# A change to a kernel

A Trainium2 kernel in raw Bass. Each change is traced through the code before it is run; then its result is given, and at the end why.

## The inputs

From the reference program:

~~~python
D_MODEL = 1024
BATCH = 1
SEQ = 256
DEPTH = 2
N_EVEN = (DEPTH + 1) // 2
N_ODD = DEPTH // 2
DIFF_HEADS = 4
DIFF_QK_DIM = 64
DIFF_V_DIM = 2 * DIFF_QK_DIM
ATTN_Q_BLOCK = 128
MOBA_HEADS = 4
MOBA_HEAD_DIM = 128
MOBA_BLOCK = 256
MOBA_TOPK = 3
MOBA_Q_CHUNK = 64
DIFF_QK_W = DIFF_HEADS * 2 * DIFF_QK_DIM
DIFF_V_W = DIFF_HEADS * DIFF_V_DIM
MOBA_W = MOBA_HEADS * MOBA_HEAD_DIM
HY_IN_W = 2 * DIFF_QK_W + DIFF_V_W + 3 * MOBA_W
HY_MIX_W = DIFF_V_W + MOBA_W
GLA_HEADS = 4
GLA_K_W = D_MODEL // 2
GLA_V_W = D_MODEL
GLA_DK = GLA_K_W // GLA_HEADS
GLA_DV = GLA_V_W // GLA_HEADS
GLA_GATE_RANK = 16
GLA_GATE_NORM = 16.0
GLA_CHUNK = 64
GLA_IN_W = 2 * GLA_K_W + 2 * GLA_V_W + GLA_GATE_RANK
D_FF = 4 * D_MODEL
ROPE_THETA = 10000.0
LN_EPS = 1e-5
RMS_EPS = 1e-5
DEEPNORM_ALPHA = (2 * DEPTH) ** 0.25
DEEPNORM_BETA = (8 * DEPTH) ** -0.25
N_MIXERS = 2
N_ATTN_LAYERS = (DEPTH + 1) // 2
N_POOL_LAYERS = DEPTH // 2
GRID_W = 64
EPS = 1e-6
HEAD_DIM = 64
N_KV_HEADS = 4
def setup_inputs(seed=0):
    out = dict(first_inputs(seed))
    for name, value in second_inputs(seed + 1).items():
        if name != "x":
            out[name + "_2"] = value
    return out
def setup_inputs(seed=0):
    import zlib
    import numpy as np
    out = dict(_drawn_inputs(seed))
    spreads = {}
    factors = {'diff_subln': 8.0,
     'gla_b_gate': 8.0,
     'gla_norm': 8.0,
     'attn_norm_2': 3.687,
     'attn_q_gain_2': 8.0,
     'attn_k_gain_2': 7.687,
     'xattn_norm_2': 7.551,
     'mem_norm_2': 5.282,
     'ffn_conv_b_2': 2.941}
    for name, (base, spread) in spreads.items():
        noise = np.random.default_rng([zlib.crc32(name.encode()), seed]).standard_normal(out[name].shape)
        drawn = base * np.exp(spread * noise) if base else spread * noise
        out[name] = jnp.asarray(drawn.astype(out[name].dtype))
    for name, factor in factors.items():
        out[name] = (out[name] * factor).astype(out[name].dtype)
    return out
~~~

## The kernel

This version passes the check below. Parts that the changes do not touch are left out, as marked.

~~~python
from contextlib import ExitStack
import numpy as np
import concourse.bass as bass
from concourse import mybir
from concourse.alu_op_type import AluOpType as ALU
ACT = mybir.ActivationFunctionType
AX = mybir.AxisListType.X
F32 = mybir.dt.float32
F32R = mybir.dt.float32r
BF16 = mybir.dt.bfloat16
U8 = mybir.dt.uint8
P = 128
# ... lines 13 to 121 left out
def build(nc, d):
    st, S = plan()
    out = d["out"]
    with ExitStack() as ctx:
# ... lines 126 to 218 left out
        def halves(b):
            return [pall[:, b:b + 2, k * T:(k + 1) * T] for k in range(2)]
        def tr_bank(t, half, base=0, pairs=None):
# ... lines 222 to 266 left out
        blk_odd = sem("blk_odd")
# ... lines 268 to 345 left out
        HY_PAIRS = []
        for t in range(TT):
            HY_PAIRS += [("diff", t, h) for h in range(4)] + [("moba", t, j) for j in range(2)]
        QK_PAIRS = [("gqa", t, j) for t in range(TT) for j in range(4)]
        XA_PAIRS = [("x", t, j) for j in range(2) for t in range(TT)]
        Q_HY, Q_QK = 0, len(HY_PAIRS)
# ... lines 352 to 555 left out
        def _(act):
# ... lines 557 to 586 left out
            def copy_low(stage, j, dst, bank, scale=1.0):
                act.wait_ge(slab_used, stage.s0 + j + 1)
                nc.scalar.activation(dst, halves(bank)[1], ACT.Copy, scale=scale).then_inc(q_low, 1)
# ... lines 590 to 592 left out
            def splits(stage, a, b):
                for j in range(a, b):
                    split(stage.s0 + j + LOOKAHEAD)
# ... lines 596 to 605 left out
            def mem_prep(l):
                if l:
                    act.wait_ge(slab_used, st["fillF"].s0 + 2)
                for half in range(2):
                    act.wait_ge(mem_normed, 2 * l + half + 1)
                    part = slice(4 * half, 4 * half + 4)
                    nc.scalar.activation(mT[:, part, 0, :], mem[l][:, part, :], ACT.Copy).then_inc(mem_hi, 1)
# ... lines 613 to 638 left out
            def blocks(base, fills, bank=4, fs=None):
                for f in fs or range(0, len(fills), 2):
# ... lines 641 to 650 left out
                    ins.then_inc(blk_odd if f % 2 else blk_even, 1)
            def softmax(pairs, q0, beside=None, before=None):
                def copy_pT(q):
                    kind, t, j = pairs[q - q0]
                    if kind != "diff":
                        return
                    w = width(kind, t)
                    act.wait_ge(pT_ready, q + 1)
                    if q >= 2:
                        act.wait_ge(pv_done, q - 1)
                    nc.scalar.activation(ar(HY_PT, 2, CH)[:, q % 2, 0:w], ps[ring(kind) + q % 2][:, 0:w], ACT.Copy).then_inc(wT_copied, 1)
                for q, (kind, t, j) in enumerate(pairs, q0):
                    w = width(kind, t)
                    pa, pt = pbuf(kind)
                    c = cols(kind, j)
                    act.wait_ge(nb_ready, q + 1)
                    if q >= 2:
                        act.wait_ge(pT_ready, q - 1)
                    for u in range(2):
                        sc = score_bank(kind, (q - q0) % ring(kind), w)
                        ins = nc.scalar.activation(ar(pa, 2, 2, T)[:, q % 2, u, 0:w], sc[:, u, :], ACT.Exp,
                                                   bias=nb[:, t, c + u:c + u + 1], accum_out=rs[:, t, c + u:c + u + 1])
                    ins.then_inc(exp_done, 1)
                    if before:
                        before(q - q0)
                    if q > q0:
                        copy_pT(q - 1)
                    if beside:
                        beside(q - q0)
            def ffn(name, base):
# ... lines 681 to 683 left out
                def group(g, i=None):
                    up = s0 + 2 * g - 1 if g else s0
                    act.wait_ge(slab_used, at(i, TURN, up + 1))
                    nc.scalar.activation(r[:, g % 2].rearrange("p (a t) -> p a t", t=T), halves(2 * (g % 2))[1], ACT.Copy).then_inc(up_low, 1)
# ... lines 688 to 704 left out
            def conv(name, l, base, cbase):
# ... lines 706 to 717 left out
                def group(g, i=None):
# ... lines 719 to 725 left out
                    nc.scalar.activation(u[:, 0], halves(0)[1], ACT.Copy).then_inc(up_low, 1)
# ... lines 727 to 734 left out
                    nc.scalar.activation(u[:, 1], halves(2)[1], ACT.Copy).then_inc(up_low, 1)
                    mid(1, cv[:, g % 2], FT2 + 2 * g, 2 * g + 1, i)
                    split(up + 1 + LOOKAHEAD, i, 12)
                    if g == CV_GROUPS - 1:
                        act.wait_ge(tail_sq, l + 1)
                        nc.scalar.activation(hh[:, g % 2, 0, :], h[:, g % 2, 0:T], ACT.Copy).then_inc(tail_hi, 1)
                        act.wait_ge(hid_sq, base + g + 1)
                        nc.scalar.activation(hh[:, g % 2, 1, :], h[:, g % 2, T:2 * T], ACT.Copy).then_inc(hid_hi, 1)
                    else:
                        act.wait_ge(hid_sq, at(i, 4, base + g + 1))
                        nc.scalar.activation(hh[:, g % 2, :, :].rearrange("p k t -> p (k t)"), h[:, g % 2, :], ACT.Copy).then_inc(hid_hi, 1)
                    if 0 < g < CV_GROUPS - 1:
                        split(up + 2 + LOOKAHEAD, i, 12)
                group(0)
                n = (CV_GROUPS - 1) // 4
                with act.Fori(0, n) as i:
                    for g in range(1, 5):
                        group(g, i)
                for g in range(1 + 4 * n, CV_GROUPS):
                    group(g)
                splits(stage, 3 * CV_GROUPS - 2, 3 * CV_GROUPS)
            def x_hi(q):
                act.wait_ge(xt_loaded[q], 16)
                nc.scalar.activation(xh[:, 2 * q:2 * q + 2, :], x_in[:, 2 * q:2 * q + 2, :], ACT.Copy).then_inc(xh_done, 1)
            def quarter_split(q):
                part = slice(q * CH, (q + 1) * CH)
                act.wait_ge(raw_loaded[0] if q == 3 else quarter_loaded[q], 16)
                nc.scalar.activation(wh[:, 0, part], raw[:, 0, part], ACT.Copy).then_inc(wh_ready if q == 3 else quarter_hi, 1)
            def half_split(h):
                part = slice(h * SLAB // 2, (h + 1) * SLAB // 2)
                act.wait_ge(raw_loaded[1] if h else half_loaded, 16)
                nc.scalar.activation(wh[:, 1, part], raw[:, 1, part], ACT.Copy).then_inc(wh_ready if h else half_hi, 1)
            for half in range(2):
                x_hi(half)
                quarter_split(2 * half)
                quarter_split(2 * half + 1)
            for half in range(2):
                x_hi(2 + half)
                half_split(half)
            nc.scalar.dma_start(ident, d["c_table"][:, C_IDENT:C_IDENT + P]).then_inc(ident_loaded, 16)
            nc.scalar.dma_start(con[:, C_MASK:C_ROPE_D], d["c_table"][:, C_MASK:C_ROPE_D]).then_inc(con_loaded, 16)
            split(2)
            nc.scalar.dma_start(con[:, C_ROPE_D:C_ALL], d["c_table"][:, C_ROPE_D:C_ALL]).then_inc(rope_loaded, 16)
            g = st["hy_in"]
            nat = ar(A_NAT, TT, 3072)
            def copy_nat(c, ts=range(TT)):
                copy_a(g, (c, 2 * c), lambda t: nat[:, t, c * CH:(c + 1) * CH], base=4 if c == 5 else 0,
                       scale={0: SCALE["diff"], 2: SCALE["moba"]}.get(c, 1.0), ts=ts)
            for c in range(5):
                splits(g, 2 * c, 2 * c + 2)
                if c == 4:
                    act.wait_ge(mem_sent, 1)
                    nc.scalar.activation(rrow[:, :], ps[4][:, 0:T], ACT.Copy).then_inc(mem_rows, 1)
                copy_nat(c)
                if c == 3:
                    mem_gain(0, 0)
                    mem_gain(0, 1)
                if c == 2:
                    rms_stats(mem_nat, nat_loaded, lambda t: 16, junk=pall[:, 4:8, :].rearrange("p (t a) n -> p t (a n)", a=2))
            act.wait_ge(lam_sum, 1)
            nc.scalar.activation(lam[:, 0:2], lam[:, 2:4], ACT.Exp).then_inc(lam_exp, 1)
# ... lines 796 to 802 stand in the diff
                nc.scalar.activation(ar(HY_SQ, TT, CH)[:, t, :], ps[out_bank("diff", t, 0)][:, :], ACT.Square).then_inc(sq_done, 1)
            def block_heads(heads):
                act.wait_ge(moba_sums, 1)
                act.wait_ge(pv_done, Q_HY + 6)
                for h in heads:
                    ins = nc.scalar.activation(xn[:, 0, CH + h * P:CH + (h + 1) * P], ps[out_bank("moba", 0, 0)][:, h * P:(h + 1) * P], ACT.Copy,
                                               scale=rr[:, 0, 8 + h:9 + h])
                if h == 3:
                    ins.then_inc(moba_free, 1)
            def beside_hy(k):
                if k == 6:
# ... lines 814 to 820 stand in the diff
            prep("hy_out", ts=(1,))
            splits(st["hy_out"], 1, 4)
            splits(st["fillA"], 0, 1)
            prep("ffn0")
            fill_out("A")
            ffn("ffn0", 0)
            ln_squares(0)
            prep("gla", ts=(0,))
            splits(st["ffn0"], 2 * SQ_GROUPS - 1, 2 * SQ_GROUPS)
            prep("gla", ts=(1,))
            fill_out("B")
            splits(st["fillB"], 0, 1)
            g = st["gla"]
            splits(g, 0, 1)
            act.wait_ge(slab_used, g.s0 + 1)
            for r in (0, 64):
                ins = nc.scalar.activation(hlow[r:r + 32, :], bank2(2)[r:r + 32, 1, :], ACT.Copy)
            ins.then_inc(bank_free, 1)
            def qk_copy(j):
                splits(g, 1 + j, 2 + j)
                copy_low(g, 1 + j, qk[:, 2 * j:2 * j + 2, :], 2 * (j % 2), P ** -0.5 if j < 2 else 1.0)
            qk_copy(0)
            for t in range(TT):
                act.wait_ge(z_ready, t + 1)
                step(nc.scalar.activation(gTmp[:, t, :], ps[4 + t][:, :], ACT.Abs))
                step(nc.scalar.activation(gTmp[:, t, :], gTmp[:, t, :], ACT.Exp, scale=-1.0))
                nc.scalar.activation(gTmp[:, t, :], gTmp[:, t, :], ACT.Ln, bias=1.0).then_inc(ln_done, 1)
            for j in (1, 2):
                qk_copy(j)
            act.wait_ge(kv_stored, 16 * 2)
            for t in range(TT):
                act.wait_ge(b_ready, t + 1)
                nc.scalar.activation(ar(GL_B, 4, T)[:, :, t * P:(t + 1) * P], bank4(6 + t), ACT.Copy).then_inc(b_copied, 1)
            qk_copy(3)
            def exps(lv):
                act.wait_ge(d_ready, lv)
                E = gE[:, lv % 2]
                if lv <= len(LEVELS):
                    nc.scalar.activation(E, E, ACT.Exp).then_inc(e_ready, 1)
                else:
                    nc.scalar.activation(E[:, :, 0:P], E[:, :, 0:P], ACT.Exp)
                    nc.scalar.activation(E[:, :, P:T], ar(GL_B, 4, T)[:, :, P:T], ACT.Exp).then_inc(e_ready, 1)
            exps(1)
            for k in range(8):
                splits(g, 5 + k, 6 + k)
                if k < 7:
                    exps(k + 2)
                if k % 2:
                    c = k // 2
                    copy_a(g, (c, 5 + 2 * c), lambda t: ar(A_NAT, TT, 2048)[:, t, c * CH:(c + 1) * CH])
            for t in range(TT):
                rv = ar(A_NAT, TT, 2048)[:, t, D:2 * D]
                act.wait_ge(bank_free, g.f0 + 4 + 5 + 8)
                nc.scalar.activation(rv, rv, ACT.Silu).then_inc(r_act, 1)
                if t == 0:
                    act.wait_ge(lv_ready, 17)
                    nc.scalar.activation(ar(GL_A01, 4, P), bank4(4), ACT.Copy).then_inc(a01_done, 1)
            for t in range(TT):
                act.wait_ge(go_ready, t + 1)
                for hp in range(2):
# ... lines 881 to 965 left out
            mem_prep(1)
# ... lines 967 to 970 left out
            for l in range(2):
# ... lines 972 to 977 left out
                def queries(j):
                    act.wait_ge(slab_used, g.s0 + j + 1)
                    nc.scalar.activation(q_hi[:, 2 * j:2 * j + 2, :], halves(2 * j)[0], ACT.Copy, scale=SCALE["x"]).then_inc(q_low, 1)
# ... lines 981 to 1061 left out
                    rms_stats(X, x_ready, x_at("pool"))
                    nc.scalar.activation(lam[:, 0:1], lam[:, 1:2], ACT.Exp, scale=0.0)
                    splits(g, 3, 4)
                    mem_values(0)
                    splits(g, 4, 5)
                    prep("xq1")
                    splits(g, 5, 6)
                    mem_values(1)
            rms_stats(X, x_ready, x_at("conv1"), (0,))
            act.wait_ge(last_half, 1)
            nc.scalar.activation(xn[:, 1, 0:CH], X[:, 1, 0:CH], ACT.Square, scale=D ** -0.5, accum_out=var[:, 1, 0:1])
            act.wait_ge(x_ready, x_count("conv1"))
            nc.scalar.activation(xn[:, 1, CH:D], X[:, 1, CH:D], ACT.Square, scale=D ** -0.5, accum_out=var[:, 1, 1:2]).then_inc(var_ready, 1)
        @block.vector
        def _(dve):
            order = [0]
            def step(ins):
                order[0] += 1
                ins.then_inc(dve_order, 1)
            def sync():
                dve.wait_ge(dve_order, order[0])
            def gate_low(s):
                high, whole = [v.rearrange("p (k n) -> p k n", n=T)[:, :, 0:P].rearrange("p k (a r) -> p k a r", a=2)
                               for v in (wh[:, s % RING, :], raw[:, s % LOWS, :])]
                nc.vector.tensor_tensor(high[:, :, :, 16:32], whole[:, :, :, 16:32], high[:, :, :, 0:16].bitcast(F32), ALU.subtract).then_inc(wl_ready, 1)
            def split(s, i=None, dstep=0):
                if s >= S:
                    return
                dve.wait_ge(wh_ready, at(i, dstep, s + 1))
                if s == st["gla"].s0:
                    gate_low(s)
                    return
                nc.vector.tensor_tensor(wl[:, s % LOWS, :], raw[:, s % LOWS, :], wh[:, s % RING, :].bitcast(F32), ALU.subtract)\
                    .then_inc(wl_ready, 1)
            def splits(stage, a, b):
                for j in range(a, b):
                    split(stage.s0 + j + LOOKAHEAD)
            def prep(name, base=0, ts=range(TT)):
                for t in ts:
                    for half in range(2):
                        dve.wait_ge(xh_done, 4 * PREPS.index(name) + 2 * t + half + 1)
                        part = slice(4 * half, 4 * half + 4), slice(t * P, (t + 1) * P)
                        dst, src, hi = xl[:, part[0], part[1]], bank4(tr_bank(t, half, base, name)), xh[:, part[0], part[1]].bitcast(F32)
                        if name == "hy_out" and half == 0:
                            nc.vector.scalar_tensor_tensor(dst, src, subln[:, 0:1], hi, ALU.mult, ALU.subtract).then_inc(bank_free, 1)
                        else:
                            nc.vector.tensor_tensor(dst, src, hi, ALU.subtract).then_inc(bank_free, 1)
            def add_low(k, dst, bank, scale=1.0):
                dve.wait_ge(q_low, k + 1)
                nc.vector.scalar_tensor_tensor(dst, halves(bank)[0], scale, dst, ALU.mult, ALU.add).then_inc(bank_free, 1)
            def gain(name):
                if name == "attn_norm":
                    dve.wait_ge(at_gain_loaded, 16)
                    return at_gain
                k = GK[name]
                dve.wait_ge(gain_loaded[k % 2], 16 * (k // 2 + 1))
                return gains[:, k % 2, :]
            def mem_apply(l):
                dve.wait_ge(mem_rows, 1)
                for half in range(2):
# ... lines 1122 to 1129 stand in the diff
            def ln_part(c, t, wait_ct, base=0):
                cs = slice(c * CH, (c + 1) * CH)
                wait_ct(c, t)
                step(nc.vector.scalar_tensor_tensor(X[:, t, cs], X[:, t, cs], ALPHA, ps[base + 2 * c + t][:, :], ALU.mult, ALU.add))
                sync()
                step(nc.vector.bn_stats(bst[:, t, c, :], X[:, t, cs]))
                if c == 1:
                    sync()
                    nc.vector.bn_aggr(mv[:, t, :], bst[:, t, :, :].rearrange("p c s -> p (c s)")).then_inc(var_ready, 1)
            def ln_center(kind, l, t):
                gg = gain(f"ln_{kind}_g{l}")
                dve.wait_ge(var_ready, norm_count(f"ln_{kind}{l}", t))
                step(nc.vector.scalar_tensor_tensor(X[:, t, :], X[:, t, :], mv[:, t, 0:1], gg, ALU.subtract, ALU.mult))
            def ln_scale(kind, l, t):
                bb = gain(f"ln_{kind}_b{l}")
                sync()
                dve.wait_ge(rstd_ready, norm_count(f"ln_{kind}{l}", t))
                nc.vector.scalar_tensor_tensor(X[:, t, :], X[:, t, :], rstd[:, t, 0:1], bb, ALU.mult, ALU.add).then_inc(x_ready, 1)
            def ln_mix(l, stage):
                w = wait_a(stage)
                if l == 0:
                    dve.wait_ge(x_loaded[0], 16)
                    dve.wait_ge(x_loaded[1], 16)
                ln_part(0, 0, w), ln_part(1, 0, w)
                ln_center("mix", l, 0), ln_scale("mix", l, 0)
                splits(stage, 1, 2)
                ln_part(0, 1, w)
                splits(stage, 2, 3)
                ln_part(1, 1, w)
                ln_center("mix", l, 1), ln_scale("mix", l, 1)
            def ln_ffn(l, f):
                w = wait_ffn(st[f"ffn{l}"].s0 + 2 * SQ_GROUPS, f)
                gg, bb = gain(f"ln_ffn_g{l}"), gain(f"ln_ffn_b{l}")
                def summed(t, c):
                    cs = slice(c * CH, (c + 1) * CH)
                    step(nc.vector.scalar_tensor_tensor(X[:, t, cs], X[:, t, cs], ALPHA, ps[4 + 2 * c + t][:, :], ALU.mult, ALU.add,
                                                        accum_out=lnsum[:, t, c:c + 1]))
                def centred(t):
                    sync()
                    nc.vector.tensor_scalar(nmean[:, t:t + 1], lnsum[:, t, 0:1], lnsum[:, t, 1:2], -1.0 / D, ALU.add, ALU.mult)\
                        .then_inc(mean_ready, 1)
                    dve.wait_ge(mean_ready, TT * l + t + 1)
                    step(nc.vector.scalar_tensor_tensor(xn[:, t, :], X[:, t, :], nmean[:, t:t + 1], gg, ALU.add, ALU.mult))
                def scaled(t):
                    sync()
                    dve.wait_ge(rstd_ready, norm_count(f"ln_ffn{l}", t))
                    nc.vector.scalar_tensor_tensor(X[:, t, :], xn[:, t, :], rstd[:, t, 0:1], bb, ALU.mult, ALU.add).then_inc(x_ready, 1)
                for c in range(2):
                    w(c, 0)
                    summed(0, c)
                centred(0)
                dve.wait_ge(ff_half, l + 1)
                summed(1, 0)
                scaled(0)
                w(1, 1)
                summed(1, 1)
                centred(1)
                scaled(1)
            def wait_a(stage):
                def w(c, t):
# ... lines 1190 to 1210 left out
                wait_ct(c, t)
                ins = nc.vector.tensor_tensor(X[:, t, cs], ps[base + 2 * c + t][:, :], X[:, t, cs], ALU.add)
                if c == 1:
                    ins.then_inc(x_ready, 1)
            def residual_rms(stage, name, gain_name):
                w = wait_a(stage) if stage is st["wo"] else wait_x(stage)
                residual(0, 0, w), residual(1, 0, w)
                if stage is st["wo"]:
                    splits(stage, 1, 2)
                rms_apply(name, gain_name, ts=(0,))
                if stage is not st["wo"]:
                    splits(stage, 1, 2)
                residual(0, 1, w)
                residual(1, 1, w)
                splits(stage, 2, 3)
                rms_apply(name, gain_name, ts=(1,))
            def rms_apply(name, gain_name, src=X, dst=xn, done=xn_ready, ts=range(TT)):
                gg = gain(gain_name)
                for t in ts:
                    dve.wait_ge(rstd_ready, norm_count(name, t))
                    nc.vector.scalar_tensor_tensor(dst[:, t, :], src[:, t, :], rstd[:, t, 0:1], gg, ALU.mult, ALU.mult).then_inc(done, 1)
            def blocks(base, fills, bank=4, fs=None):
                for f in fs or range(1, len(fills), 2):
                    kind, n = fills[f]
                    dve.wait_ge(blk_T, base + f + 1)
                    if kind:
                        for a in range(2):
                            kp = key_pairs(kind, n + a)
                            for u in range(2):
                                hs = slice(64 * u, 64 * u + 64)
                                ins = nc.vector.tensor_copy(kp[hs, u, :], bank2(bank + f % 4)[hs, a, :])
                    else:
                        ins = nc.vector.tensor_copy(qk[:, n:n + 2, :], bank2(bank + f % 4))
                    ins.then_inc(blk_odd, 1)
            def softmax(pairs, q0, after, first=None):
                def post(q):
                    kind, t, j = pairs[q - q0]
                    w = width(kind, t)
                    if kind == "diff":
                        c = cols(kind, j)
                        p = ar(pbuf(kind)[0], 2, 2, T)[:, q % 2]
                        dve.wait_ge(exp_done, q + 1)
                        step(nc.vector.reciprocal(rr[:, t, c + 1:c + 2], rs[:, t, c + 1:c + 2]))
                        sync()
                        step(nc.vector.scalar_tensor_tensor(rr[:, t, c:c + 1], rs[:, t, c:c + 1], rr[:, t, c + 1:c + 2], lam[:, 2:3],
                                                            ALU.mult, ALU.mult))
                        sync()
                        nc.vector.scalar_tensor_tensor(p[:, 0, 0:w], p[:, 1, 0:w], rr[:, t, c:c + 1], p[:, 0, 0:w],
                                                       ALU.mult, ALU.add).then_inc(diff_w, 1)
                    else:
                        dve.wait_ge(pT_ready, q + 1)
                        if q >= 2:
                            dve.wait_ge(pv_done, q - 1)
                        nc.vector.tensor_copy(ar(pbuf(kind)[1], 2, CH)[:, q % 2, 0:2 * w], ps[ring(kind) + q % 2][:, 0:2 * w]).then_inc(pT_copied, 1)
                for q, (kind, t, j) in enumerate(pairs, q0):
                    w = width(kind, t)
                    c = cols(kind, j)
                    if q == q0 + 2:
                        post(q - 1)
# ... lines 1270 to 1276 stand in the diff
                    if q >= q0 + 3:
                        after(q - q0 - 3)
                post(q0 + len(pairs) - 1)
                for k in range(len(pairs) - 3, len(pairs)):
                    after(k)
            def heads_out(dst, src, col, n, w, t):
                return nc.vector.tensor_tensor(dst.rearrange("p (h w) -> p h w", w=w), src.rearrange("p (h w) -> p h w", w=w),
                                               rr[:, t, col:col + n].unsqueeze(2).to_broadcast([P, n, w]), ALU.mult)
            def rope(x, tmp, g, half, cos, sin):
                xg = x.rearrange("p (g a h) -> p g a h", a=2, h=half)
                tg = tmp.rearrange("p (g a h) -> p g a h", a=2, h=half)
                for a in range(2):
                    tab = sin[:, a * half:(a + 1) * half].unsqueeze(1).to_broadcast([P, g, half])
                    step(nc.vector.tensor_tensor(tg[:, :, a, :], xg[:, :, 1 - a, :], tab, ALU.mult))
                sync()
                xw = x.rearrange("p (g w) -> p g w", w=2 * half)
                step(nc.vector.tensor_tensor(xw, xw, cos.unsqueeze(1).to_broadcast([P, g, 2 * half]), ALU.mult))
                sync()
                return nc.vector.tensor_tensor(x, x, tmp, ALU.add)
            def ffn(name, base, lbase):
                stage = st[name]
                s0 = stage.s0
                r, h = ar(SQ_R, 2, CH), ar(SQ_H, 2, CH)
                def group(g, i=None):
                    r2 = r[:, g % 2].rearrange("p (a t) -> p a t", t=T)
                    dve.wait_ge(up_low, at(i, TURN // 2, lbase + g + 1))
                    nc.vector.tensor_tensor(r2, halves(2 * (g % 2))[0], r2, ALU.add).then_inc(bank_free, 1)
                    dve.wait_ge(bank_free, at(i, TURN // 2, stage.f0 + 4 + g + 1))
                    nc.vector.scalar_tensor_tensor(h[:, g % 2, :], r[:, g % 2, :], 0.0, r[:, g % 2, :], ALU.max, ALU.mult).then_inc(hid_sq, 1)
                    dve.wait_ge(hid_hi, at(i, TURN // 2, base + g + 1))
                    nc.vector.tensor_tensor(hl[:, g % 2, :, :].rearrange("p k t -> p (k t)"), h[:, g % 2, :],
                                            hh[:, g % 2, :, :].rearrange("p k t -> p (k t)").bitcast(F32), ALU.subtract).then_inc(hid_lo, 1)
                split(s0 + LOOKAHEAD)
                group(0)
                n = (SQ_GROUPS - 2) // (TURN // 2)
                with dve.Fori(0, n) as i:
                    for g in range(1, 1 + TURN // 2):
                        split(s0 + 2 * g - 1 + LOOKAHEAD, i, TURN)
                        split(s0 + 2 * g + LOOKAHEAD, i, TURN)
                        group(g, i)
                for g in range(1 + n * TURN // 2, SQ_GROUPS - 1):
                    splits(stage, 2 * g - 1, 2 * g + 1)
                    group(g)
                g = SQ_GROUPS - 1
                splits(stage, 2 * g - 1, 2 * g)
                group(g)
                splits(stage, 2 * g, 2 * g + 1)
            def conv(name, l, base, cbase, lbase):
                stage = st[name]
                s0 = stage.s0
                cg, cv, sg, h = ar(CV_G, 2, 2, T), ar(CV_V, 2, 2, T), ar(CV_S, 2, CH), ar(CV_H, 2, CH)
                u = ar(CV_U, 2, 2, T)
                def sums(part, e, i):
                    dve.wait_ge(up_low, at(i, 8, lbase + e + 1))
                    nc.vector.tensor_tensor(u[:, part], halves(2 * part)[0], u[:, part], ALU.add).then_inc(bank_free, 1)
                def taps(part, dst, ft, e, i):
                    dve.wait_ge(conv_mid, at(i, 8, cbase + e + 1))
                    for a in range(2):
                        ins = nc.vector.scalar_tensor_tensor(dst[:, a, 1:T], u[:, part, a, 0:T - 1], cw[:, l, 0, bass.ds(at(i, 8, ft + a), 1)],
# ... lines 1336 to 1402 left out
                for g in range(1 + 4 * n, CV_GROUPS - 1):
                    group(g)
                last_group()
                splits(stage, 3 * CV_GROUPS - 2, 3 * CV_GROUPS - 1)
            def x_lo(q):
                dve.wait_ge(xh_done, q + 1)
                nc.vector.tensor_tensor(xl[:, 2 * q:2 * q + 2, :], x_in[:, 2 * q:2 * q + 2, :], xh[:, 2 * q:2 * q + 2, :].bitcast(F32),
                                        ALU.subtract).then_inc(bank_free, 1)
            def quarter_split(q):
                part = slice(q * CH, (q + 1) * CH)
                dve.wait_ge(wh_ready if q == 3 else quarter_hi, 1 if q == 3 else q + 1)
                nc.vector.tensor_tensor(wl[:, 0, part], raw[:, 0, part], wh[:, 0, part].bitcast(F32), ALU.subtract)\
                    .then_inc(wl_ready if q == 3 else quarter_lo, 1)
            def half_split(h):
                part = slice(h * SLAB // 2, (h + 1) * SLAB // 2)
                dve.wait_ge(wh_ready if h else half_hi, 2 if h else 1)
                nc.vector.tensor_tensor(wl[:, 1, part], raw[:, 1, part], wh[:, 1, part].bitcast(F32), ALU.subtract).then_inc(wl_ready if h else half_lo, 1)
            for half in range(2):
                x_lo(half)
                quarter_split(2 * half)
                quarter_split(2 * half + 1)
            for half in range(2):
                x_lo(2 + half)
                half_split(half)
            split(2)
            g = st["hy_in"]
            nat = ar(A_NAT, TT, 3072)
            splits(g, 0, 4)
            dve.wait_ge(small_loaded, 16 * 7)
            pairs4 = lam_in[:, :, :].rearrange("p (a b) w -> p a b w", b=2)
            step(nc.vector.tensor_tensor(pairs4[:, :, 0, :], pairs4[:, :, 0, :], pairs4[:, :, 1, :], ALU.mult))
            sync()
            nc.vector.tensor_reduce(lam[:, 2:4], pairs4[:, :, 0, :], AX, ALU.add).then_inc(lam_sum, 1)
            dve.wait_ge(con_loaded, 16)
            nc.vector.tensor_copy(maskbf, cmask).then_inc(maskbf_ready, 1)
            nc.vector.tensor_copy(identbf, ident).then_inc(maskbf_ready, 1)
            dve.wait_ge(rope_loaded, 16)
            for k in range(2):
                gk = qkg[:, k, :]
                step(nc.vector.tensor_tensor(ropeg[:, 2 * k, :, :], rope_x[0], gk.unsqueeze(1).to_broadcast([P, TT, 64]), ALU.mult))
                for a in range(2):
                    def half(v, b):
                        return v.rearrange("p t (x b h) -> p (t x) b h", b=2, h=16)[:, :, b, :]
                    gs = gk.rearrange("p (x b h) -> p x b h", b=2, h=16)[:, :, 1 - a, :]
                    for t in range(TT):
                        so = ropeg[:, 2 * k + 1, t, :].rearrange("p (x b h) -> p x b h", b=2, h=16)[:, :, a, :]
                        si = rope_x[1][:, t, :].rearrange("p (x b h) -> p x b h", b=2, h=16)[:, :, a, :]
                        step(nc.vector.tensor_tensor(so, si, gs, ALU.mult))
            nc.vector.tensor_scalar(subln[:, :], subln[:, :], (1.0 - LAMBDA_INIT) * P ** 0.5, None, ALU.mult).then_inc(subln_scaled, 1)
            dve.wait_ge(subln_scaled, 1)
            splits(g, 4, 6)
            dve.wait_ge(bank_free, g.f0 + 4 + 4)
            for t in range(TT):
                rope(nat[:, t, 0:1024], xn[:, 0, :], 16, 32, rope_d[0][:, t, :], rope_d[1][:, t, :]).then_inc(rope_done, 1)
                dve.wait_ge(rope_done, t + 1)
            splits(g, 6, 8)
            dve.wait_ge(bank_free, g.f0 + 4 + 8)
            for t in range(TT):
                rope(nat[:, t, 1024:2048], xn[:, 0, :], 8, 64, rope_m[0][:, t, :], rope_m[1][:, t, :]).then_inc(rope_done, 1)
                dve.wait_ge(rope_done, 2 + t + 1)
# ... lines 1463 to 1470 stand in the diff
            sync()
            step(nc.vector.tensor_scalar(lam[:, 2:3], lam[:, 2:3], LAMBDA_INIT, None, ALU.subtract))
            def moba_out():
                dve.wait_ge(pv_done, Q_HY + 12)
                step(nc.vector.reciprocal(rr[:, 1, 8:12], rs[:, 1, 8:12]))
                sync()
                heads_out(xn[:, 1, CH:D], ps[out_bank("moba", 1, 0)][:, :], 8, 4, P, 1)
            def diff_sums(t):
                dve.wait_ge(sq_done, t + 1)
                nc.vector.tensor_reduce(var[:, t, 0:4], ar(HY_SQ, TT, CH)[:, t, :].rearrange("p (h w) -> p h w", w=P), AX, ALU.add)\
                    .then_inc(var_ready, 1)
            def diff_out(t):
                dve.wait_ge(rstd_ready, norm_count("hy_heads", t))
# ... lines 1484 to 1489 stand in the diff
                    dve.wait_ge(exp_done, Q_HY + 6)
# ... lines 1491 to 1497 stand in the diff
            diff_out(1)
            splits(st["hy_out"], 0, 1)
            prep("hy_out", ts=(1,))
            ln_mix(0, st["hy_out"])
            prep("ffn0")
            splits(st["hy_out"], 3, 4)
            splits(st["fillA"], 0, 1)
            ffn("ffn0", 0, 0)
            ln_ffn(0, 0)
            prep("gla")
            splits(st["ffn0"], 2 * SQ_GROUPS - 1, 2 * SQ_GROUPS)
            splits(st["fillB"], 0, 1)
            g = st["gla"]
            splits(g, 0, 2)
            def qk_sum(j):
                add_low(j, qk[:, 2 * j:2 * j + 2, :], 2 * (j % 2), P ** -0.5 if j < 2 else 1.0)
            qk_sum(0)
            gg = ar(GL_G, TT, CH)
            for t in range(TT):
                dve.wait_ge(ln_done, t + 1)
                nc.vector.scalar_tensor_tensor(gg[:, t, :], ps[4 + t][:, :], 0.0, gTmp[:, t, :], ALU.min, ALU.subtract).then_inc(g_ready, 1)
            for j in range(1, 4):
                splits(g, 1 + j, 2 + j)
                qk_sum(j)
            dve.wait_ge(bank_free, g.f0 + 9)
            att = ar(GL_ATT, TT, 4, P)
            dve.wait_ge(pool_init, 3)
            def decayed(lv):
                s = (LEVELS + [P])[lv - 1]
                z2, e2 = two(ar(GL_Z, 2, 4, T)[:, lv % 2], s), two(gE[:, lv % 2], s)
                q2, k2 = two(qk[:, 0:4, :], s), two(qk[:, 4:8, :], s)
                dve.wait_ge(e_ready, lv)
                if lv >= 3:
                    dve.wait_ge(lv_ready, 2 * (lv - 2) + 2)
                nc.vector.tensor_tensor(z2[:, :, 0, :], k2[:, :, 0, :], e2[:, :, 0, :], ALU.mult)
                nc.vector.tensor_tensor(z2[:, :, 1, :], q2[:, :, 1, :], e2[:, :, 1, :], ALU.mult).then_inc(zlev_ready, 1)
            def place(lv):
                m = lvmask[:, lv * P:(lv + 1) * P].unsqueeze(1).to_broadcast([P, 4, P])
                for t in range(TT):
                    dve.wait_ge(lv_ready, 2 * lv + t + 1)
                    if lv:
                        dve.wait_ge(lv_done, 2 * (lv - 1) + t + 1)
                    nc.vector.copy_predicated(att[:, t, :, :], m, bank4(4 + 2 * (lv % 2) + t)).then_inc(lv_done, 1)
            for k in range(8):
                splits(g, 5 + k, 6 + k)
                if k:
                    place(k - 1)
                decayed(k + 1)
            place(7)
            for t in range(TT):
                rv = ar(A_NAT, TT, 2048)[:, t, D:2 * D].rearrange("p (h w) -> p h w", w=T)
                dve.wait_ge(r_act, t + 1)
                nc.vector.tensor_tensor(rv, rv, glag[:, :].unsqueeze(1).to_broadcast([P, 4, T]), ALU.mult).then_inc(sr_done, 1)
            def gla_sums(t):
                dve.wait_ge(sq_done, TT + t + 1)
                nc.vector.tensor_reduce(var[:, t, 0:4], xn[:, t, :].rearrange("p (h w) -> p h w", w=T), AX, ALU.add).then_inc(var_ready, 1)
            gla_sums(0)
            for t in range(TT):
                dve.wait_ge(rstd_ready, norm_count("gla_heads", t))
                for hp in range(2):
# ... lines 1558 to 1680 left out
            mem_prep(1)
            residual_rms(st["wo"], "xattn0", "xattn_norm0")
            for l in range(2):
# ... lines 1684 to 1687 left out
                def queries(j):
                    high, rest = q_hi[:, 2 * j:2 * j + 2, :].bitcast(F32), qk[:, 8 + 2 * j:10 + 2 * j, :]
                    dve.wait_ge(q_low, 4 + 4 * l + j + 1)
                    step(nc.vector.scalar_tensor_tensor(rest, halves(2 * j)[0], SCALE["x"], high, ALU.mult, ALU.subtract))
                    sync()
                    nc.vector.scalar_tensor_tensor(q_lo[:, 2 * j:2 * j + 2, :], halves(2 * j)[1], SCALE["x"], rest, ALU.mult, ALU.add)\
# ... lines 1694 to 1797 left out
        def _(pe):
# ... lines 1799 to 1882 left out
            def project_out(stage, src, w, v, between=None, first=True):
                if first:
# ... lines 1885 to 2149 left out
            def blocks_done(base, fills):
                pe.wait_ge(blk_even, (base + 1) // 2 + (len(fills) + 1) // 2)
                pe.wait_ge(blk_odd, (base + 1) // 2 + len(fills) // 2)
            def blocks(base, fills, src, w, v, warm=0, warm_at=0, bank=4, fs=None):
                ea = (base + 1) // 2
                fs = fs or range(len(fills))
                for f in fs:
# ... lines 2157 to 2159 left out
                    if f >= 4:
                        pe.wait_ge(blk_even if f % 2 == 0 else blk_odd, ea + (f - 4) // 2 + 1)
# ... lines 2162 to 2243 left out
            def attention(pairs, q0, v, scored=0, transposed=0, before_last=None):
                n = ring(pairs[0][0])
                for k in range(scored, n - 1):
                    scores(q0 + k, k, *pairs[k])
                for k, pair in enumerate(pairs):
                    a = k + n - 1
                    if scored <= a < len(pairs):
                        scores(q0 + a, a % n, *pairs[a])
                    if before_last and k == len(pairs) - 1:
                        before_last()
                    if k >= transposed:
                        probs_T(q0 + k, *pair)
                    if k:
                        values(q0 + k - 1, *pairs[k - 1], v)
                values(q0 + len(pairs) - 1, *pairs[-1], v)
# ... lines 2259 to 2279 left out
            def first_scores(half):
                if half == 0:
                    hy_blocks(range(4, 8))
                    pe.wait_ge(bank_free, st["hy_in"].f0 + 4 + 10)
                    for k in range(3):
                        if k == 2:
                            pe.wait_ge(blk_even, 3)
                        scores(Q_HY + k, k, *HY_PAIRS[k])
            def first_probs_T():
                for k in range(2):
                    probs_T(Q_HY + k, *HY_PAIRS[k])
# ... lines 2291 to 2297 left out
            attention(HY_PAIRS, Q_HY, nat, scored=3, transposed=2, before_last=first_tile)
            project_out(st["hy_out"], xn, xn_ready, xn_at("hy_heads"), first=False)
# ... lines 2300 to 2365 left out
            project_out(st["gla_out"], xn, xn_ready, xn_at("gla_heads"), first=False)
# ... lines 2367 to 2385 left out
            def first_quad():
                pe.wait_ge(blk_even, 4 + 2)
                pe.wait_ge(blk_odd, 4 + 1)
# ... lines 2389 to 2397 left out
            pe.wait_ge(blk_odd, 4 + 2)
# ... lines 2399 to 2424 left out
            project_out(st["wo"], None, None, None, last_pairs, first=False)
# ... lines 2426 to 2652 left out
~~~

## The check

Each version is built for the chip and then run in the instruction-level simulator with its race detector on. The run must end, and the outputs must be finite and agree with the reference within bounds. A version can fail by a data race, a semaphore race, a deadlock, NaN or inf, wrong values, a read of memory that it has not written, or a refusal by the build. The simulator fills memory that was never written with NaN and refuses most reads of bytes that still belong to an earlier tile.

## Change 1, to the kernel above

~~~diff
--- before.py
+++ after.py
@@ -796,7 +796,6 @@
             blocks(0, HY_FILLS, 2, range(4))
             splits(g, 10, 11)
             mem_prep(0)
-            splits(g, 11, 12)
             blocks(0, HY_FILLS, 2, (4, 6))
             def diff_squares(t):
                 act.wait_ge(pv_done, Q_HY + 6 * t + 4)
@@ -814,7 +813,12 @@
                     diff_squares(0)
                 if k in (8, 9):
                     block_heads((2 * k - 16, 2 * k - 15))
-            softmax(HY_PAIRS, Q_HY, beside_hy, lambda k: copy_nat(5, (k // 2,)) if k in (1, 3) else None)
+            def ahead_hy(k):
+                if k == 1:
+                    splits(g, 11, 12)
+                if k in (1, 3):
+                    copy_nat(5, (k // 2,))
+            softmax(HY_PAIRS, Q_HY, beside_hy, ahead_hy)
             prep("hy_out", ts=(0,))
             diff_squares(1)
             splits(st["hy_out"], 0, 1)
@@ -1122,8 +1126,8 @@
                     dve.wait_ge(mem_gained, 2 * l + half + 1)
                     v = mem[l][:, 4 * half:4 * half + 4, :]
                     nc.vector.tensor_tensor(v, v, rrow[:, :].unsqueeze(1).to_broadcast([P, 4, T]), ALU.mult).then_inc(mem_normed, 1)
-            def mem_prep(l):
-                for half in range(2):
+            def mem_prep(l, halves=range(2)):
+                for half in halves:
                     dve.wait_ge(mem_hi, 2 * l + half + 1)
                     part = slice(4 * half, 4 * half + 4)
                     nc.vector.tensor_tensor(mT[:, part, 1, :], mem[l][:, part, :], mT[:, part, 0, :].bitcast(F32), ALU.subtract).then_inc(mem_lo, 1)
@@ -1270,7 +1274,7 @@
                     dve.wait_ge(scores_ready, q + 1)
                     sc = score_bank(kind, (q - q0) % ring(kind), w)
                     nc.vector.tensor_reduce(nb[:, t, c:c + 2], sc, AX, ALU.max, negate=True).then_inc(nb_ready, 1)
-                    if first and q == q0:
+                    if first and q == q0 + 2:
                         first()
                     if q > q0 and q != q0 + 2:
                         post(q - 1)
@@ -1463,8 +1467,7 @@
                 splits(g, 8 + t, 9 + t)
                 if t == 0:
                     mem_apply(0)
-            splits(g, 10, 11)
-            mem_prep(0)
+            dve.wait_ge(blk_odd, 2)
             blocks(0, HY_FILLS, 2, (5, 7))
             dve.wait_ge(lam_exp, 1)
             step(nc.vector.tensor_tensor(lam[:, 2:3], lam[:, 1:2], lam[:, 0:1], ALU.subtract))
@@ -1484,6 +1487,8 @@
                 dst = xn[:, t, 0:CH].rearrange("p (h w) -> p h w", w=P)
                 nc.vector.tensor_tensor(dst, bank4(out_bank("diff", t, 0)), rstd[:, t, 0:4].unsqueeze(2).to_broadcast([P, 4, P]), ALU.mult).then_inc(xn_ready, 1)
             def beside_hy(k):
+                if k in (0, 2):
+                    mem_prep(0, (k // 2,))
                 if k == 4:
                     diff_sums(0)
                 if k == 5:
@@ -1491,7 +1496,7 @@
                     nc.vector.reciprocal(rr[:, 0, 8:12], rs[:, 0, 8:12]).then_inc(moba_sums, 1)
                 if k == 7:
                     diff_out(0)
-            softmax(HY_PAIRS, Q_HY, beside_hy, lambda: splits(g, 11, 12))
+            softmax(HY_PAIRS, Q_HY, beside_hy, lambda: splits(g, 10, 12))
             prep("hy_out", ts=(0,))
             diff_sums(1)
             moba_out()
~~~

### Trace

1. The diff, in order.
   - ACT, before softmax: `splits(g, 11, 12)` is removed from between `mem_prep(0)` and `blocks(0, HY_FILLS, 2, (4, 6))`. It touches raw, wh and wh_ready.
   - ACT, softmax: `ahead_hy` replaces the lambda. At k == 1 it does that split, then `copy_nat(5, (0,))`; at k == 3 it does `copy_nat(5, (1,))`.
   - DVE, `mem_prep(l, halves=range(2))`: the halves become selectable. It touches mem[l], mT, mem_hi and mem_lo.
   - DVE, softmax: `first()` moves from q == q0 to q == q0 + 2.
   - DVE, before softmax: `splits(g, 10, 11)` and `mem_prep(0)` are replaced by `dve.wait_ge(blk_odd, 2)`.
   - DVE, `beside_hy`: `mem_prep(0, (k // 2,))` is called at k 0 and 2.
   - DVE, softmax call: `first` becomes `splits(g, 10, 12)`.

2. Slab numbers. The prologue splits slabs 0 and 1 in pieces and then calls `split(2)`, and the stage loop continues with `split(stage.s0 + j + LOOKAHEAD)` from j = 0. If the sequence is gapless, LOOKAHEAD is 3 and g.s0 is 0. So j = 10 is slab 13 and j = 11 is slab 14. Chunk 5 of hy_in uses slabs 10 and 11, whose splits (j = 7 and 8) precede the change on both engines. The two moved splits therefore feed hy_out. ACT order is still 13, 14, then 15 after softmax; DVE order is still 12, 13, 14, 15. wh_ready and wl_ready keep their numbering.

3. Is blk_odd still safe with two incrementing engines? ACT's `ins.then_inc(blk_odd if f % 2 else blk_even, 1)` over `range(4)` raises blk_odd at f = 1 and f = 3, to 2. DVE raises it for f = 5 and 7, to 4. In the old order DVE waited for mem_hi 1 and 2, which ACT increments after its four blocks, so DVE's increments came later. That wait has gone with `mem_prep(0)`. The new `dve.wait_ge(blk_odd, 2)` stands directly before DVE's blocks. The only increments that can have occurred then are ACT's two, because DVE's own follow the wait. PE's `wait_ge(... blk_odd, ea + (f - 4) // 2 + 1)` gives 1 for f = 5 and 2 for f = 7, and only ACT can meet either. ACT's later call (4, 6) touches blk_even alone. The order closes on the new wait.

4. Can that wait hang? ACT reaches f = 3 with no need of DVE's fills 5 or 7. Before `mem_prep(0)` ACT has `splits(g, 10, 11)` after the blocks, so neither stands ahead of the increments. What ACT needs from `mem_apply(0)` was issued by DVE in the preceding loop. It closes.

5. Does the new DVE wait in `first` form a cycle with ACT? DVE by hand:
   - q0: waits scores_ready 1, reduces, nb_ready 1.
   - q0+1: reduces, nb_ready 2, then `post(q0)`, needing exp_done 1.
   - q0+2: `post(q0+1)` first, needing exp_done 2; then scores_ready 3, nb_ready 3; then `first`, needing wh_ready 14 and 15.

   ACT by hand:
   - k = 0: nb_ready 1, two exps, exp_done 1.
   - k = 1: nb_ready 2, exps, exp_done 2, then `before(1)`: split of slab 14, then copy_nat, then copy_pT(0).

   ACT's split sits after exp_done 2 and before anything that needs nb_ready 3. DVE has by `first` published nb_ready 3 and diff_w 1 and 2. No ACT step up to the split awaits what DVE does after `first`.

6. What does ACT's split of slab 14 need? ACT's `split` body is left out. It must await the raw load and presumably use of an older slab. The loader's wait is also left out. The raw buffer is indexed `s % LOWS`, and the prologue uses wl slots 0 and 1 at once, so LOWS is at least 2. Of the low splits, reload of 14's slot then depends at the latest on that of slab 12. DVE did that as `splits(g, 8 + t, 9 + t)` at t = 1, before softmax. Postponing slab 13's low does not enter that chain.

7. If the split also needs slab 11 used, can PE get there? `first_scores(0)` does fills 4 to 7, waits `bank_free`, and issues scores 0, 1 and 2, with blk_even 3 for the third. Blocks 4 and 6 now precede the split on ACT, so they cannot be held by it. Where slab 11 stands beside `first_probs_T` is left out. In either order the transposes for q 0 and 1 have their inputs: exp_done 2 and diff_w 2 come before both `first` and the split. `copy_nat(5, (0,))`, already at k = 1 in the old code, needs chunk 5 itself. No cycle shows.

8. Do the wl writes stay ordered? DVE's split waits `wh_ready >= s + 1` before reading wh and raw, here 14 and 15. The wl slot carries no other printed guard on DVE, so its reuse rests on what ACT's split awaited; that relation is by slab number and is unchanged. Consumption of slabs 13 and 14 is in hy_out after slab 12. PE's wl_ready waits are left out, but DVE reaches both lows during softmax without waiting on hy_out. It closes.

9. `mem_prep` by halves. `after(0)` runs at q0+3 with half 0: waits mem_hi 1 and increments mem_lo to 1. `after(2)` runs at q0+5 with half 1: mem_hi 2, mem_lo 2. The pair list has TT * 6 entries; with SEQ 256 and P 128 TT is 2, so 12 pairs and both calls occur once. ACT issues both mem_hi increments before its softmax, so neither wait can block. The parameter name hides the outer `halves` helper only inside this function, which does not call it. The default keeps `mem_prep(1)` over both halves.

10. Are its bytes ordered? mem[0] is written by DVE in `mem_apply`, signalled by mem_normed; ACT waits for mem_normed, copies, and signals mem_hi; DVE waits for that. This matters because the Trainium skill, on the Vector engine, says that its drain does not make a same-engine read-after-write safe. The chain through mem_hi supplies the semaphore. mT's high part is ordered by the same wait. The write touches mT index 1 only. PE readers of mem_lo are left out; the fill stages using memory keys follow hy_out in both printed programs, after DVE's k = 2.

11. Could something overwrite mem[0] or mT between the old and the new place? ACT's first exps into the probability buffer were formerly behind DVE's mem_prep through nb_ready 1, and now are not. The addresses are left out. mT must survive until the fills, and ACT's high part already sat in it across the whole softmax, so mT cannot share those bytes. For mem[0] the printed code shows no overlap and no writer in this span.

12. Other consequences of the removed waits. DVE's blocks (5, 7) read banks after `blk_T` and write key pairs or qk; they no longer follow ACT's mem_prep and slab 13 split, which touch mem, mT, raw and wh only. The lam update keeps its `lam_exp` wait and its `sync()`; its last step is covered by the `sync()` in the first `post`. Other callers that pass `first`, if any, would stand in left-out lines; for one, the call would only come two pairs later.

13. Weighing. The risks are the two-engine blk_odd and a cycle through `first`. The first closes on `dve.wait_ge(blk_odd, 2)`. The second closes because exp_done 2 precedes ACT's moved split and nb_ready 3 precedes DVE's wait for it. What remains is unseen aliasing of mem[0]. The riskiest new access is DVE's late read of mem[0] and mT high, closed by `dve.wait_ge(mem_hi, 2 * l + half + 1)`. The forecast is that the version passes.

Verdict before the run: it passes the check (chance of passing: 86 in 100).

### Result

The version passed the check.

## Why change 1 passed

A near version failed with a semaphore race:

~~~text
SemaphoreRace: DVE (I-2934) increments semaphore 150:blk_odd from 2 to 3 and is not ordered after PE (I-5542)'s wait for it >= 2, which can be met by Activation (I-869) (incremented it to 2) and also by this update: on hardware the wait may pass after either.
~~~

From that version to this one:

~~~diff
--- before.py
+++ after.py
@@ -1468,4 +1468,5 @@
                 if t == 0:
                     mem_apply(0)
+            dve.wait_ge(blk_odd, 2)
             blocks(0, HY_FILLS, 2, (5, 7))
             dve.wait_ge(lam_exp, 1)
~~~

The weak place is `blk_odd`, raised by two engines. ACT raises it to 2 at fills 1 and 3; DVE raises it to 4 at fills 5 and 7. PE waits for `ea + (f - 4) // 2 + 1`, with ea 0: 1 before fill 5, 2 before fill 7.

In the earlier kernel DVE's `mem_prep(0)` waited on `mem_hi`, which ACT raises only after those four blocks, so DVE's increments came after ACT's second. The change moves `mem_prep(0)` into softmax and puts `dve.wait_ge(blk_odd, 2)` in its place.

The near version differs by that line alone. Its message says that PE's wait for >= 2 can be met by ACT's update and also by DVE's update from 2 to 3. DVE's fill 5 follows `blk_T` 6, and PE's fill 5 had waited only for 1, so nothing there requires ACT's fill 3 to be finished. DVE's increment could supply the second count and let PE write fill 7 into `bank + f % 4`, the bank of fill 3, while ACT reads it. That harm is likely, not run on a chip; the Trainium skill's PSUM page calls two engines on one bank and quadrant at once a collision.

The deciding rule: an increment that a >= wait did not count, but that could also meet it, must be ordered after the wait or after the increments that the wait counted.

The trace in hindsight. The forecast was right, and step 3 decided it: PE's values 1 and 2 and DVE's increments to 3 and 4 recount correctly, and the near run confirms that the added wait is needed. One clause of step 7 is false: `diff_w` 2 need not come before ACT's split. DVE raises it after exp_done 2, beside that split, and what the transposes need is only that it does not wait for the split. The forecast does not depend on the clause. Steps 6 and 7 rest on ACT's `split` body, the loader and part of PE, all left out; step 10 rests on left-out `mem_lo` readers, and step 11 on left-out addresses, with its claim about mT a guess. The pass settles, for the simulator, the doubts about a cycle through `first` and about aliasing of mem[0].

To carry over. When a block is moved away from before increments of a semaphore that two engines raise, check whether its waits were what put one engine's increments after the other's, and whether a wait on that count replaces them.
